# A change to a kernel

A Trainium2 kernel in Tile. Each change is traced through the code before it is run; then its result is given, and at the end why.

## The inputs

From the reference program:

~~~python
D_MODEL = 1024
BATCH = 1
SEQ = 256
DEPTH = 1
N_META = 16
ATTN_HEADS = 4
ATTN_HEAD_DIM = 64
ATTN_VALUE_DIM = 2 * ATTN_HEAD_DIM
ATTN_WIDTH = ATTN_HEADS * ATTN_VALUE_DIM
CONV_WIDTH = D_MODEL - ATTN_WIDTH
CONV_K = 3
MIX_WIDTH = ATTN_WIDTH + CONV_WIDTH
IN_PROJ_WIDTH = 3 * ATTN_WIDTH + 3 * CONV_WIDTH
N_EXPERTS = 16
EC_CAPACITY_FACTOR = 2
D_FF_EXPERT = 2 * D_MODEL
ROPE_THETA = 10000.0
Q_BLOCK = 128
NORM_EPS = 1e-6
N_BRANCHES = 4
BRANCH_WIDTH = 512
D_FF = 4 * D_MODEL
DN_HEADS = 4
DN_HEAD_DIM = 128
DN_CONV = 4
DN_CHUNK = 64
MLA_HEADS = 4
MLA_Q_RANK = 256
MLA_KV_RANK = 128
MLA_NOPE = 128
MLA_ROPE = 64
MLA_V = 128
MLA_QK_DIM = MLA_NOPE + MLA_ROPE
SG_GROUPS = 4
SG_GROUP_DIM = 128
SG_CHUNK = 128
FOX_HEADS = 4
FOX_HEAD_DIM = 128
D_IN = sum(IN_SPLITS)
_drawn_inputs = setup_inputs
def setup_inputs(seed=0):
    out = dict(first_inputs(seed))
    for name, value in second_inputs(seed + 1).items():
        if name != "x":
            out[name + "_2"] = value
    return out
def setup_inputs(seed=0):
    import zlib
    import numpy as np
    out = dict(_drawn_inputs(seed))
    spreads = {}
    factors = {'lambda_q1': 8.0,
     'attn_subln_g': 3.729,
     'ffn_norm_g': 3.964,
     'mla_q_norm_g_2': 6.351,
     'mla_kv_norm_g_2': 3.432,
     'mla_qk_q_g_2': 6.075,
     'mla_qk_k_g_2': 6.016,
     'fox_q_norm_g_2': 4.181,
     'fox_k_norm_g_2': 4.613,
     'dn_out_norm_g_2': 3.466,
     'sg_v_norm_g_2': 4.938,
     'sg_b_s_2': 3.411}
    for name, (base, spread) in spreads.items():
        noise = np.random.default_rng([zlib.crc32(name.encode()), seed]).standard_normal(out[name].shape)
        drawn = base * np.exp(spread * noise) if base else spread * noise
        out[name] = __import__('jax').numpy.asarray(drawn.astype(out[name].dtype))
    for name, factor in factors.items():
        out[name] = (out[name] * factor).astype(out[name].dtype)
    return out
~~~

## The kernel

This version passes the check below. Parts that the changes do not touch are left out, as marked.

~~~python
from contextlib import ExitStack, nullcontext
import numpy as np
import concourse.bass as bass
import concourse.tile as tile
from concourse import mybir
F32 = mybir.dt.float32
F32R = mybir.dt.float32r
BF = mybir.dt.bfloat16
I32 = mybir.dt.int32
AF = mybir.ActivationFunctionType
ALU = mybir.AluOpType
AX = mybir.AxisListType
PSUM = bass.MemoryType.PSUM
EPS = 1e-6
NE = 16
CAP = 34
# ... lines 17 to 19 left out
CONST = {}
def _consts():
    f = np.float32
    out, at = [], 0
    def put(name, a):
        nonlocal at
        a = np.asarray(a, f)
        full = np.zeros((128, a.shape[1]), f)
        full[: a.shape[0]] = a
        CONST[name] = (at, a.shape[1], a.shape[0])
        out.append(full)
        at += a.shape[1]
# ... lines 32 to 47 left out
    return np.concatenate(out, axis=1)
# ... lines 49 to 51 left out
def persistent(g, ctx):
# ... lines 53 to 55 left out
    g.cst = ctx.enter_context(tc.tile_pool(name="cst", bufs=1))
    g.ident = g.cst.tile([128, 128], F32, name="ident")
# ... lines 58 to 70 left out
def load_ident(g):
    at, n, _ = CONST["ident"]
    g.nc.scalar.dma_start(g.ident, g.I["consts"][:, at : at + n])
def load_const(g, pool, name, tag=None, dma=None):
    at, n, rows = CONST[name]
# ... lines 76 to 80 left out
        self.tiles, self.per, self.cols = tiles, per, cols
# ... lines 82 to 100 left out
def load2(g, src, loads=1):
    nc = g.nc
    r = buffer(g)
    if r.shape[1] == 4096:
        for i in range(loads):
            cs = slice(i * 4096 // loads, (i + 1) * 4096 // loads)
# ... lines 107 to 116 left out
def chunk(g, src, a, b, cols=False, rv=None):
    rv = load(g, src, a, b) if rv is None else rv
    if cols:
        n, per = 2, b // 2
        xs = [rv[:, :, i * per : i * per + per] for i in range(2)]
    else:
        per = max(1, a // 2)
        n = a // per
        xs = [rv[:, i * per : i * per + per] for i in range(n)]
    hs, ls = zip(*(split(g, x)[:2] for x in xs))
# ... lines 127 to 152 left out
def block1(g):
    tc, nc, I = g.tc, g.nc, g.I
# ... lines 155 to 160 left out
    px = cM.enter_context(tc.tile_pool(name="px", bufs=1, side="right"))
# ... lines 162 to 169 left out
    qT = px.tile([128, 4, L1], F32, tag="qT", name="qT")
    kT = px.tile([128, 4, L1], F32, tag="kT", name="kT")
    with ExitStack() as cA:
        sm = cA.enter_context(tc.tile_pool(name="sm1", bufs=4))
        pA = cA.enter_context(tc.tile_pool(name="pA", bufs=1))
# ... lines 175 to 190 left out
        at = CONST["rot"][0]
# ... lines 192 to 207 left out
        R = pA.tile([128, L1], F32, name="R")
        R2 = pA.tile([128, L1], F32, name="R2")
        ones = pA.tile([128, 128], F32, name="ones1")
# ... lines 211 to 226 left out
        def turn(i, before):
# ... lines 228 to 317 left out
        def softmax_T(s, rows):
            nm = sm.tile([128, 2], F32, tag="nm", name="nm")
            nc.vector.tensor_reduce(nm[:rows], s[:rows, :, :L1], axis=AX.X, op=ALU.max, negate=True)
            e = wA.tile([128, 2, L1], F32, tag="e", name="e")
            sums = sm.tile([128, 2], F32, tag="sums", name="sums")
# ... lines 323 to 420 left out
        def late_loads():
            nc.sync.dma_start(gw, I["w_router"][0].rearrange("(k p) e -> p k e", p=128))
            for t, n in ((trif, "tri"), (g.iota, "iota")):
                at, cols, rows = CONST[n]
# ... lines 425 to 491 left out
                        atth = px.tile([128, 4, L1], F32R, tag="qT", name="atth")
# ... lines 493 to 514 left out
    g.rx = rx = g.cl.enter_context(tc.tile_pool(name="rx", bufs=1, **tw))
# ... lines 516 to 519 left out
    g.S = rx.tile([128, 2, 8, CAP], F32R, name="S")
# ... lines 521 to 523 left out
    with ExitStack() as c1:
        pB = c1.enter_context(tc.tile_pool(name="pB", bufs=1, **tw))
# ... lines 526 to 534 left out
        tri = pB.tile([128, 128], BF, name="tri")
        trim = pB.tile([16, MR], BF, name="trim")
        one = pB.tile([128, 128], BF, name="one")
# ... lines 538 to 543 left out
        four = pB.tile([128, NE], F32, name="four")
# ... lines 545 to 561 left out
        for c in range(4):
            cs = slice(c * 256, c * 256 + 256)
# ... lines 564 to 616 left out
        with tc.issue_after(ins.ins):
            nc.vector.tensor_copy(g.h[:, :, cs], p.rearrange("p (t f) -> p t f", t=2))
        ins = nc.scalar.activation(aff, z, AF.Exp)
        with tc.issue_after(ins.ins):
            nc.scalar.activation(x2[:, cs], pm[:MR, :256], AF.Copy)
        nc.vector.tensor_reduce(st, aff, axis=AX.X, op=ALU.add)
# ... lines 623 to 626 left out
        for i, (rows, col) in enumerate(TT):
            ins = nc.tensor.transpose(affT_p[:NE, col : col + rows], aff[:rows, i], g.ident[:rows, :rows])
# ... lines 629 to 640 left out
        nc.scalar.activation(selm.rearrange("p (o t) -> p o t", o=3), mb(affT[:, 0:16], 3), AF.Relu, scale=-1.0)
        p = pt.tile([128, 512], F32, tag="pt", name="sel_p")
        for i, (rows, col) in enumerate(TT):
# ... lines 644 to 646 left out
            nc.tensor.transpose(p[:rows, i * NE : i * NE + NE], src, g.ident[:NE, :NE])
# ... lines 648 to 652 left out
        for i in range(2):
# ... lines 654 to 657 left out
            ins = nc.tensor.matmul(o, tri, st3[:, i], start=False, stop=True)
# ... lines 659 to 665 left out
        ph = c1.enter_context(tc.tile_pool(name="hs", bufs=2, side="right", **tw))
        for i in range(2):
            a = rt.tile([128, 1024], F32R, tag=f"hh{i}", name=f"hh{i}")
            b = rt.tile([128, 1024], F32R, tag=f"hl{i}", name=f"hl{i}")
            hs = ph.tile([128, 1024], F32, tag="hs", name="hs")
            with tc.issue_after(late):
                nc.scalar.activation(a, g.h[:, i], AF.Copy, scale=r[:, i : i + 1])
            with tc.issue_after(late):
                nc.scalar.activation(hs, g.h[:, i], AF.Copy, scale=r[:, i : i + 1])
            nc.gpsimd.tensor_tensor(b, hs, a.bitcast(F32), op=ALU.subtract)
# ... lines 676 to 678 left out
        ml = slice(32, 48)
# ... lines 680 to 683 left out
        nc.gpsimd.tensor_tensor(g.hm[ml], x2[ml], g.hm[ml].bitcast(F32), op=ALU.subtract)
def places(g, hf):
    nc = g.nc
    es = slice(hf * 8, hf * 8 + 8)
    io = g.iota.rearrange("p (o c) -> p o c", o=1)
    ps = g.pos[:, :, es].rearrange("p t (e o) -> p t e o", o=1)
    for i in range(3):
        rows = MR if i == 2 else 128
        nc.vector.tensor_tensor(
            g.Sm if i == 2 else g.S[:, i],
            io[:rows].to_broadcast([rows, 8, CAP]),
            ps[:rows, i].to_broadcast([rows, 8, CAP]),
            op=ALU.is_equal,
        )
def weigh(g, hf):
    es = slice(hf * 8, hf * 8 + 8)
    for i in range(2):
        ins = g.nc.gpsimd.tensor_tensor(
            g.Sg[:, i, :, 0:CAP],
            g.S[:, i].bitcast(F32),
            g.aff[:, i, es].rearrange("p (e o) -> p e o", o=1).to_broadcast([128, 8, CAP]),
# ... lines 705 to 707 left out
def gather(g, ps):
    nc = g.nc
    parts = [(h[i], g.S[:, i]) for i in range(2) for h in (g.hh, g.hl)] + [(g.hm, g.Sm)]
    for k in range(8):
        p = ps.tile([128, 512], F32, tag="mt", name="gat_p")
        o = p[:, : 8 * CAP]
        for n, (h, S) in enumerate(parts):
            nc.tensor.matmul(
                o, h.rearrange("t (c p k) -> t c k p", c=4, k=2)[:, k // 2, k % 2], S.rearrange("p e c -> p (e c)"),
# ... lines 717 to 724 left out
def moe(g, pc):
    tc, nc, I = g.tc, g.nc, g.I
    HALF = (slice(0, 64), slice(64, 128))
    with ExitStack() as c:
# ... lines 729 to 734 left out
        for e in range(g.NEXP):
# ... lines 736 to 747 left out
            for i in range(2):
                for n in range(2):
                    nc.tensor.matmul(
                        sT_p[HALF[n], i * 128 : i * 128 + 128], g.Sg[:, i, e % 8], g.ident, start=True, stop=True
# ... lines 752 to 756 left out
            for nm, weights in (("g", I["w_gate"]), ("u", I["w_up"])):
                p = ps.tile([128, 2, 512], F32, tag="p" + nm, bufs=1, name="p" + nm)
                for c in range(4):
                    rows = weights[0, e, c * 256 : c * 256 + 256]
                    for k, w in enumerate(load2(g, rows.rearrange("(p k) f -> p (k f)", k=2))):
# ... lines 762 to 764 left out
                for fh in range(2):
                    s = wk.tile([128, 512], F32, tag="s", name="s" + nm)
                    if nm == "g":
# ... lines 768 to 772 left out
                    for j in range(4):
                        nc.tensor.transpose(pt[:, j * 128 : j * 128 + 128], sv[:, j], g.ident)
                    if nm == "g":
# ... lines 776 to 787 left out
            if final:
                g.hp = [ps.tile([128, 2, 512], F32, tag=t, bufs=1, name="h_sum") for t in ("pg", "pu")]
                for i in range(2):
                    for n in range(2):
                        nc.tensor.matmul(
                            g.hp[i][:, n], g.ident, g.h[:, i, n * 512 : n * 512 + 512], start=True, stop=False
                        )
            py = ps.tile([128, 512], F32, tag="py", bufs=2, name="py")
            for q in range(4):
                rows = I["w_down"][0, e, q * 512 : q * 512 + 512].rearrange("(p k) f -> p (k f)", k=4)
                for i, w in enumerate(load2(g, rows, 2 if e == g.NEXP - 1 and q == 3 else 1)):
# ... lines 799 to 807 left out
                        pn[n], sT[HALF[n], i * 128 : i * 128 + 128], ys[HALF[n]], start=not final, stop=True
                    )
                for n in range(0 if final else 2):
                    d = g.h[:, i, n * 512 : (n + 1) * 512]
                    g.lastv = nc.vector.tensor_tensor(d, pn[n], d, op=ALU.add)
        if g.W[3]:
            keep_warm(g, g.W[3], ins, ps.tile([128, 512], F32, tag="mt", name="warm"))
    return q2
BIG = 1.0e30
def _consts2():
    f = np.float32
    out, at = [], 0
    def put(name, a):
        nonlocal at
        a = np.asarray(a, f)
        CONST[name] = (at + CONSTS1.shape[1], a.shape[1], 128)
        out.append(np.broadcast_to(a, (128, a.shape[1])))
        at += a.shape[1]
    i = np.arange(128)
    r, c = i[:, None], i[None, :]
# ... lines 828 to 838 stand in the diff
    put("inv", inv[None, :])
    return np.concatenate(out, axis=1)
CONSTS = np.ascontiguousarray(np.concatenate([CONSTS1, _consts2()], axis=1))
def params2(g, pool):
    nc, I = g.nc, g.I
    q = Ctx()
    q.todo = []
    def dma(*a):
        q.todo.append(a)
    def row(name, src, n):
        t = pool.tile([128, n], F32, name="r_" + name)
        dma(t, src.broadcast_to([128, n]))
        return t
    q.inv = load_const(g, pool, "inv", dma=dma)
    q.tri0 = load_const(g, g.rt, "tri", tag="hh1", dma=dma)
    q.rows = g.rt.tile([98, 128], F32, tag="hl0", name="p_rows")
    nc.gpsimd.memset(q.rows, 0.0)
    q.vec = pool.tile([128, 98], F32, name="p_vec")
    q.n = 0
    def vec(src):
# ... lines 859 to 893 left out
def params2_calc(g, q, pw, pw2):
# ... lines 895 to 897 left out
    nc.tensor.transpose(pw[:, 0:98], q.rows, g.ident[:98, :98])
    nc.vector.tensor_copy(q.vec, pw[:, 0:98])
    for t, c in ((q.cw, 0.5), (q.og, 0.5), (q.gq, msc), (q.gqr, msc), (q.fqg, 128 ** -0.5)):
        nc.vector.tensor_scalar(t, t, c, None, op0=ALU.mult)
    for gi in range(4):
        nc.tensor.transpose(pw2[:, gi * 128 : gi * 128 + 128], q.sgw[:, gi], g.ident)
    nc.vector.tensor_tensor(q.wsT, v4(pw2), mb(q.tri0), op=ALU.mult)
# ... lines 905 to 911 left out
    nc.vector.tensor_scalar(n, ang, float(1.0 / (2 * np.pi)), magic, op0=ALU.mult, op1=ALU.add)
    nc.vector.tensor_scalar(n, n, -magic, None, op0=ALU.add)
    c1 = 6.28125
    rest = 2 * np.pi - c1
    c2 = float((np.array([rest], np.float32).view(np.uint32) & np.uint32(0xFFFFF000)).view(np.float32)[0])
    c3 = float(np.float32(rest - c2))
# ... lines 918 to 923 left out
    nc.vector.tensor_scalar(n, n, -1.0, float(np.pi / 2), op0=ALU.mult, op1=ALU.add)
    nc.scalar.activation(q.cos, n, AF.Sin)
def hb(ap, n=4):
    rows = ap.shape[0]
    return ap.rearrange("p (h o) -> p h o", o=1).to_broadcast([rows, n, 128])
def mb(ap, n=4):
    rows, c = ap.shape
    return ap.rearrange("p (o c) -> p o c", o=1).to_broadcast([rows, n, c])
def v4(ap, n=4):
    return ap.rearrange("p (h c) -> p h c", h=n)
BANK = dict(pj="pj", ml="pj", tr="pt", dl="pd", sg="pt", at="pa", ao="pa")
BANK["as"] = "pa"
BANKS = dict(pj=3, pt=2, pd=1, pa=2)
WORK = dict(
    cu="dnu", su="dnu", cc="c1k", ae="c1k", mr="c1k", sy="c1k", so="c1k", aT="pT", hdn="hd", hml="hd", hfx="hd", hsg="hd"
)
WORKS = dict(dnu=2, c1k=2, pT=2, hd=2)
def block2(g, q):
    tc, nc, I = g.tc, g.nc, g.I
    TS = [slice(0, 128), slice(128, 256)]
    tw = dict(reuse_waits="tile")
    g.cm.close()
    g.cl.close()
    g.slots = []
    with ExitStack() as c0:
        sm = c0.enter_context(tc.tile_pool(name="sm2", bufs=3, **tw))
# ... lines 950 to 954 left out
        px = c1.enter_context(tc.tile_pool(name="px2", bufs=1, **tw))
        xh = px.tile([128, 8, 256], F32R, name="x2h")
        xl = px.tile([128, 8, 256], F32R, name="x2l")
        def to_T(hn, gain, xh, xl, ptp, ks=range(8)):
            done = []
            for k in ks:
                p = ptp("nT_p")
                for t in range(2):
                    nc.tensor.transpose(p[:, TS[t]], hn[t][:, k * 128 : (k + 1) * 128], g.ident)
                a = nc.scalar.activation(xh[:, k], p[:, :256], AF.Copy, scale=gain[:, k : k + 1])
                b = nc.vector.scalar_tensor_tensor(
                    xl[:, k], p[:, :256], gain[:, k : k + 1], xh[:, k].bitcast(F32), op0=ALU.mult, op1=ALU.subtract
# ... lines 967 to 976 left out
        for t in range(2):
            for n in range(2):
                ns = slice(n * 512, n * 512 + 512)
# ... lines 980 to 994 left out
        def bank(role, name):
            tag = BANK[role]
            return pq[tag].tile([128, 512], F32, tag=tag, name=name)
        ms = tn.tile([128, 2, 2], F32, tag="pos", name="fms")
        nc.vector.tensor_reduce(ms, ss, axis=AX.X, op=ALU.add)
# ... lines 1000 to 1012 left out
        with tc.issue_after(v.ins):
            for n in range(2):
                ns = slice(n * 512, n * 512 + 512)
                for t in range(2):
                    nc.vector.tensor_scalar(hn[t][:, ns], ys[t][:, ns], r[:, 1, t : t + 1], None, op0=ALU.mult)
        for k in range(0, 8, 2):
            with tc.issue_after(a.ins):
                a, v = to_T(hn, q.n1, xh, xl, lambda nm: bank("tr", nm), (k, k + 1))[-1]
# ... lines 1021 to 1029 left out
        def tick(n=g.TK):
            while n and live:
# ... lines 1032 to 1036 left out
                live.append(t) if t is not g.first else live.insert(g.FP, t)
# ... lines 1038 to 1046 left out
        def proj_A(col, n, done, ticks=g.TK):
            for c in range(0, n, 256):
                wh, wl = chunk(g, W[:, col + c : col + c + 256].rearrange("(k p) f -> p k f", p=128), 8, 256, cols=True)
                for j in range(2):
                    p = bank("pj", "pA_p")
                    o = p[:, :256]
                    js = slice(j * 128, j * 128 + 128)
# ... lines 1054 to 1056 left out
                        nc.tensor.matmul(o, wl[:, k, js], xh[:, k], start=False, stop=(k == 7))
                    done(c // 128 + j, o)
                    tick(ticks)
        def proj_B(col, n, ready=None):
            ps = [bank("pj", "pB_p") for _ in range(2)]
            for kh in range(2):
                wh, wl = ready[kh] if ready else chunk(
                    g, W[kh * 512 : kh * 512 + 512, col : col + n].rearrange("(k p) f -> p k f", p=128), 4, n
                )
                for k2 in range(2):
                    for t in range(2):
                        o = ps[t][:, :n]
                        for kk in (2 * k2, 2 * k2 + 1):
                            K = kh * 4 + kk
                            nc.tensor.matmul(o, xh[:, K, TS[t]], wh[:, kk], start=(K == 0), stop=False)
                            nc.tensor.matmul(o, xh[:, K, TS[t]], wl[:, kk], start=False, stop=False)
                            nc.tensor.matmul(o, xl[:, K, TS[t]], wh[:, kk], start=False, stop=(K == 7))
                    tick()
            return ps
        pm = c1.enter_context(tc.tile_pool(name="mg2", bufs=1))
        mg = pm.tile([128, 8, 256], F32, name="merged")
# ... lines 1078 to 1085 stand in the diff
        pD = c1.enter_context(tc.tile_pool(name="pD", bufs=1))
        pS = c1.enter_context(tc.tile_pool(name="pS", bufs=1))
        w2 = c1.enter_context(tc.tile_pool(name="w2", bufs=2))
        def new_branch():
            return (
                pb.tile([128, 4, 256], F32R, tag="brh", name="brh"),
                pb.tile([128, 4, 256], F32R, tag="brl", name="brl"),
            )
        def slot(tag, shape, dt=F32):
            return pS.tile(shape, dt, tag=tag, name="s" + tag)
        def work(role, shape, name):
            tag = WORK[role]
            return w2.tile(shape, F32, tag=tag, bufs=WORKS[tag], name=name)
        def heads(role, nm):
            return work(role, [128, 4, 128], nm)
        def junk(n):
            return pS.tile([128, n], BF, tag="junk", name="junk")
        def row_rstd(x, n, width, norm):
            sq = junk(width)
            ss = sm.tile([128, n], F32, tag=f"rrs{n}", name="rr_ss")
            for i in range(n):
                nc.scalar.activation(sq, x[:, i], AF.Square, accum_out=ss[:, i : i + 1])
            return rstd(g, sm, ss, 128, n, norm, tag=f"rr{n}")
        def heads_T(dst, src, gain, tsl):
            n = src.shape[1]
            p = bank("tr", "hT_p")
            for h in range(n):
                nc.tensor.transpose(p[:, h * 128 : h * 128 + 128], src[:, h], g.ident)
            pv = p[:, : n * 128].rearrange("p (h c) -> p h c", h=n)
            if gain is None:
# ... lines 1116 to 1126 left out
        qT = pD.tile([128, 4, 256], F32, tag="sC", name="dn_qT")
        kT = pD.tile([128, 4, 256], F32, tag="sA", name="dn_kT")
        vT = pD.tile([128, 4, 256], F32, tag="sB", name="dn_vT")
        def conv_silu(dst, blk, p):
# ... lines 1131 to 1133 left out
            c = work("cc", [128, 256], "dn_c")
# ... lines 1135 to 1141 left out
        abk = [pD.tile([128, 456], F32, name=f"abk{t}") for t in range(2)]
        od = [None]
        def delta():
            gg = pD.tile([128, 2, 4], F32, name="dn_g")
            beta = pD.tile([128, 2, 4], F32, name="dn_beta")
            nea = pD.tile([128, 4], F32, name="dn_nea")
# ... lines 1148 to 1156 left out
            yield
            gp = bank("dl", "g_p")
            for t in range(2):
                nc.tensor.matmul(gp[:, t * 4 : t * 4 + 4], q.bt, gg[:, t], start=True, stop=True)
                nc.tensor.matmul(gp[:, 8 + t * 4 : 12 + t * 4], q.bo, gg[:, t], start=True, stop=True)
                for c in range(2):
                    at = 16 + 8 * t + 4 * c
                    nc.tensor.matmul(gp[:, at : at + 4], q.half[:, c], gg[:, t], start=True, stop=True)
            gcs = pD.tile([128, 2, 4], F32, name="gcs")
            nc.vector.tensor_copy(gcs, v4(gp[:, 0:8], 2))
            egc = pD.tile([128, 2, 4], F32, name="egc")
            nc.scalar.activation(egc, v4(gp[:, 0:8], 2), AF.Exp)
            ekd = pD.tile([128, 2, 4], F32, name="ekd")
            nc.vector.tensor_tensor(ekd, v4(gp[:, 8:16], 2), gcs, op=ALU.subtract)
            nc.scalar.activation(ekd, ekd, AF.Exp)
            glb = pD.tile([128, 4, 4], F32, name="glb")
            nc.scalar.activation(glb, v4(gp[:, 16:32], 4), AF.Exp)
            bw = pD.tile([128, 2, 4], F32, name="bw")
            nc.vector.tensor_tensor(bw, beta, egc, op=ALU.mult)
            yield
            khT = pD.tile([128, 2, 4, 128], F32, name="khT")
            kw = pD.tile([128, 2, 4, 128], F32, name="kw")
            kd = pD.tile([128, 2, 4, 128], F32, name="kd")
# ... lines 1180 to 1191 stand in the diff
                    nc.tensor.transpose(p[:, h * 128 : h * 128 + 128], fn(h), g.ident)
                return v4(p)
            for t in range(2):
                p = four_T(lambda h: kT[:, h, TS[t]], "k_p")
                kh = heads("hdn", "kh")
                r = row_rstd(p, 4, 128, 1.0)
                nc.vector.tensor_tensor(kh, p, hb(r), op=ALU.mult)
                yield
                nc.vector.tensor_tensor(kw[:, t], kh, hb(bw[:, t]), op=ALU.mult)
                nc.gpsimd.tensor_tensor(kd[:, t], kh, hb(ekd[:, t]), op=ALU.mult)
                p = four_T(lambda h: kh[:, h], "kh_p")
                nc.scalar.activation(khT[:, t], p, AF.Copy)
                yield
                p = four_T(lambda h: vT[:, h, TS[t]], "v_p")
                nc.vector.tensor_tensor(vb[:, t], p, hb(beta[:, t]), op=ALU.mult)
                yield
            qsq = pD.tile([128, 4, 256], F32, tag="sA", name="q_sq")
            nc.scalar.activation(qsq, qT, AF.Square)
            qp = bank("dl", "qss_p")
            for t in range(2):
                for h in range(4):
                    nc.tensor.matmul(
                        qp[:, t * 4 + h : t * 4 + h + 1], qsq[:, h, TS[t]], q.ones[:, 0:1], start=True, stop=True
                    )
            rq = rstd(g, sm, qp[:, 0:8], 128, 8, 1.0, tag="rq")
# ... lines 1217 to 1224 stand in the diff
                R = bank("dl", "R_p")
# ... lines 1226 to 1295 stand in the diff
            S = None
            for c in range(4):
                t, ro = c // 2, slice(64 * (c % 2), 64 * (c % 2) + 64)
                cs = slice(64 * c, 64 * c + 64)
                vn = mk("e2" if c % 2 else "e3")
                if S is None:
                    nc.vector.tensor_copy(vn[ro], vb[ro, t])
                else:
                    p = bank("dl", "wS_p")
                    for h in range(4):
                        nc.tensor.matmul(
                            p[ro, h * 128 : h * 128 + 128], kw[:, t, h, ro], S[:, h], start=True, stop=True
                        )
                    nc.vector.tensor_tensor(vn[ro], vb[ro, t], v4(p)[ro], op=ALU.subtract)
                    yield
                if c < 3:
                    p = bank("dl", "dS_p")
                    for h in range(4):
                        nc.tensor.matmul(
                            p[:, h * 128 : h * 128 + 128], kd[ro, t, h], vn[ro, h], start=True, stop=True
                        )
                    Sn = mk("e0" if c % 2 else "e1")
                    if S is None:
                        nc.scalar.activation(Sn, v4(p), AF.Copy)
                    else:
                        nc.gpsimd.tensor_tensor(Sn, S, hb(glb[:, c]), op=ALU.mult)
                        nc.vector.tensor_tensor(Sn, v4(p), Sn, op=ALU.add)
                    yield
                p = bank("dl", "o_p")
                for h in range(4 if S is not None else 0):
                    hs = slice(h * 128, h * 128 + 128)
# ... lines 1327 to 1333 stand in the diff
                yield
        zs = [None, None]
        def dn_out(br):
            bh, bl = br
            for t in range(2):
                o = od[0][:, t]
                r = row_rstd(o, 4, 128, 128)
                y = heads("hdn", "dn_o2")
                nc.vector.tensor_tensor(y, o, hb(r), op=ALU.mult)
                nc.vector.tensor_tensor(y, y, v4(zs[t]), op=ALU.mult)
                yield
                p = bank("tr", "dnT_p")
                for h in range(4):
                    nc.tensor.transpose(p[:, h * 128 : h * 128 + 128], y[:, h], g.ident)
                nc.scalar.activation(bh[:, :, TS[t]], v4(p), AF.Copy, scale=q.og)
                nc.vector.scalar_tensor_tensor(
                    bl[:, :, TS[t]], v4(p), q.og, bh[:, :, TS[t]].bitcast(F32), op0=ALU.mult, op1=ALU.subtract
                )
                yield
        def attention(qk, vv, bias, br):
            bh, bl = br
            for h in range(4):
                es = []
                for t in range(2):
                    n = 128 * (t + 1)
                    s = bank("as", "s_p")
                    pairs = qk(h)
                    for i, (a, b) in enumerate(pairs):
                        nc.tensor.matmul(
                            s[:, :n], a[:, TS[t]], b[:, :n], start=(i == 0), stop=(i == len(pairs) - 1)
# ... lines 1364 to 1373 left out
                yield
                pp = bank("at", "pT_p")
                nc.tensor.transpose(pp[:, 0:128], es[0][:, 0:128], g.ident)
                nc.tensor.transpose(pp[:, 128:256], es[1][:, 0:128], g.ident)
                nc.tensor.transpose(pp[:, 256:384], es[1][:, 128:256], g.ident)
                pT = work("aT", [128, 384], "pT")
                nc.scalar.activation(pT, pp[:, 0:384], AF.Copy)
                yield
                o = bank("ao", "oT_p")
# ... lines 1383 to 1386 left out
                nc.vector.tensor_tensor(bl[:, h], o[:, :256], bh[:, h].bitcast(F32), op=ALU.subtract)
                yield
        def rope(dst, src, n, t):
            cs = mb(q.cos[:, t], n)
            sn = mb(q.sin[:, t], n)
            a, b = src[:, :, 0:32], src[:, :, 32:64]
            for lo, x, y, op in ((0, a, b, ALU.subtract), (32, b, a, ALU.add)):
                tm = pS.tile([128, n, 32], F32, tag=f"rtm{n}", name="r_tm")
                d = dst[:, :, lo : lo + 32]
                nc.vector.tensor_tensor(d, x, cs, op=ALU.mult)
# ... lines 1397 to 1399 left out
        def latent_c():
            ml.cTh = slot("vn", [128, 3, 256], F32R)
            ml.cTl = slot("gu", [128, 3, 256], F32R)
            for t in range(2):
# ... lines 1404 to 1412 left out
                yield
                p = bank("tr", "cT_p")
                for j in range(3):
                    nc.tensor.transpose(p[:, j * 128 : j * 128 + 128], y[:, j * 128 : j * 128 + 128], g.ident)
                for j in range(3):
                    gn = q.mq[:, j : j + 1] if j < 2 else q.mkv
                    o = p[:, j * 128 : j * 128 + 128]
                    nc.scalar.activation(ml.cTh[:, j, TS[t]], o, AF.Copy, scale=gn)
                    nc.vector.scalar_tensor_tensor(
                        ml.cTl[:, j, TS[t]], o, gn, ml.cTh[:, j, TS[t]].bitcast(F32), op0=ALU.mult, op1=ALU.subtract
                    )
                yield
        def latent_q():
# ... lines 1426 to 1428 left out
            for t in range(2):
                qs = slot("fB1", [128, 4, 192])
                for i, (a, b) in enumerate(((0, 384), (384, 768))):
                    p = bank("ml", "uq_p")
                    o = p[:, : b - a]
                    for k in range(2):
                        nc.tensor.matmul(o, ml.cTh[:, k, TS[t]], wh[:, k, a:b], start=(k == 0), stop=False)
                        nc.tensor.matmul(o, ml.cTh[:, k, TS[t]], wl[:, k, a:b], start=False, stop=False)
                        nc.tensor.matmul(o, ml.cTl[:, k, TS[t]], wh[:, k, a:b], start=False, stop=(k == 1))
                    nc.scalar.activation(qs[:, 2 * i : 2 * i + 2], o.rearrange("p (h c) -> p h c", h=2), AF.Copy)
                r = row_rstd(qs, 4, 192, 192)
                nc.vector.tensor_tensor(
                    qs, qs, r.rearrange("p (h o) -> p h o", o=1).to_broadcast([128, 4, 192]), op=ALU.mult
                )
                qr = work("mr", [128, 4, 64], "ml_qr")
                nc.vector.tensor_tensor(qr, qs[:, :, 128:192], mb(q.gqr), op=ALU.mult)
                qr2 = work("mr", [128, 4, 64], "ml_qr2")
                rope(qr2, qr, 4, t)
                heads_T(ml.qnT, qs[:, :, 0:128], q.gq, TS[t])
                heads_T(ml.qrT, qr2.rearrange("p (a b) c -> p a (b c)", b=2), None, TS[t])
                yield
        def latent_k():
# ... lines 1451 to 1455 left out
            for t in range(2):
                kn = heads("hml", "ml_kn")
                for i in range(2):
                    p = bank("ml", "ukv_p")
                    ns = slice(i * 512, i * 512 + 512)
                    nc.tensor.matmul(p, ml.cTh[:, 2, TS[t]], wh[:, 0, ns], start=True, stop=False)
                    nc.tensor.matmul(p, ml.cTh[:, 2, TS[t]], wl[:, 0, ns], start=False, stop=False)
                    nc.tensor.matmul(p, ml.cTl[:, 2, TS[t]], wh[:, 0, ns], start=False, stop=True)
# ... lines 1464 to 1476 left out
                nc.vector.tensor_tensor(kn, kn, hb(r), op=ALU.mult)
# ... lines 1478 to 1482 left out
                nc.vector.tensor_tensor(
                    k4, mb(y2), r.rearrange("p (h o) -> p h o", o=1).to_broadcast([128, 4, 64]), op=ALU.mult
                )
                heads_T(ml.knT, kn, q.gk, TS[t])
                p = bank("tr", "kT_p")
                for a in range(2):
                    nc.tensor.transpose(
                        p[:, a * 128 : a * 128 + 128], k4[:, 2 * a : 2 * a + 2].rearrange("p b c -> p (b c)"), g.ident
                    )
                for b in range(2):
                    bs = slice(64 * b, 64 * b + 64)
                    nc.scalar.activation(ml.krT[bs, b::2, TS[t]], v4(p[bs, :256], 2), AF.Copy)
                yield
        def latent():
            yield from latent_c()
            yield from latent_q()
            yield from latent_k()
# ... lines 1500 to 1505 left out
        lf = pD.tile([128, 2, 4], F32, name="lf")
        def fox_qk(col, dst, gn):
            ps = proj_B(col, 512)
            for t in range(2):
                s = heads("hfx", "fx_s")
                p = v4(ps[t])
                r = row_rstd(p, 4, 128, 128)
                nc.vector.tensor_tensor(s, p, hb(r), op=ALU.mult)
                heads_T(dst, s, gn, TS[t])
        def fox_v():
            ps = proj_B(4552, 256)
            for t in range(2):
                nc.scalar.activation(fx.v[:, t, 0:2], v4(ps[t][:, :256], 2), AF.Copy)
            ps = proj_B(4808, 260)
            for t in range(2):
                nc.scalar.activation(fx.v[:, t, 2:4], v4(ps[t][:, :256], 2), AF.Copy)
# ... lines 1522 to 1524 left out
        def forget(br):
            cp = bank("as", "cum_p")
            nc.tensor.matmul(cp[:, 0:4], q.tri, lf[:, 0], start=True, stop=True)
            nc.tensor.matmul(cp[:, 4:8], q.ones, lf[:, 0], start=True, stop=False)
            nc.tensor.matmul(cp[:, 4:8], q.tri, lf[:, 1], start=False, stop=True)
            nF = pD.tile([128, 2, 4], F32, name="nF")
            nc.vector.tensor_copy(nF, v4(cp[:, 0:8], 2))
            yield
            B = [slot("fB0", [128, 4, 128]), slot("fB1", [128, 4, 256])]
            for ct in range(2):
                dg = heads("hfx", "fdg")
                nc.gpsimd.tensor_tensor(dg, mb(g.ident), hb(nF[:, ct]), op=ALU.mult)
                p = bank("as", "nF_p")
                nc.tensor.matmul(p, q.ones, dg.rearrange("p h c -> p (h c)"), start=True, stop=True)
                for t in range(ct, 2):
                    d = B[t][:, :, ct * 128 : ct * 128 + 128]
                    nc.vector.tensor_tensor(d, v4(p), hb(nF[:, t]), op=ALU.subtract)
# ... lines 1542 to 1710 left out
        if True:
# ... lines 1712 to 1725 left out
            def ff1(f):
                wh, wl = chunk(g, I["w_ff1_2"][0, :, f * 256 : f * 256 + 256].rearrange("(k p) f -> p k f", p=128), 8, 256, cols=True)
                hs = []
# ... lines 1729 to 1745 left out
            hs = ff1(0)
# ... lines 1747 to 1756 left out
            for f in range(16):
# ... lines 1758 to 1772 left out
                hs = nxt
# ... lines 1774 to 1778 left out
def body(tc, I, out, dbg=None, hin=None, nexp=NE, N1=5, N2=2, N3=1, W=1447106000, NH=112290033, HF=24, PT=2, LEAD=2, NA=0, TK=3, FP=1, SB=2, RAW2=3, H1=1, W0=16060600):
# ... lines 1780 to 1783 left out
    g.tc, g.nc, g.I, g.out, g.dbg, g.NEXP, g.BRB = tc, tc.nc, I, out, dbg, nexp, 1
    g.nslot1, g.nslot2, g.nslot3 = N1, N2, N3
    with ExitStack() as ctx:
        persistent(g, ctx)
        pc = ctx.enter_context(tc.tile_pool(name="pc2", bufs=1))
        g.cm, g.cl = ExitStack(), ExitStack()
# ... lines 1790 to 1799 left out
        else:
            with ExitStack() as cw:
                pp = cw.enter_context(tc.tile_pool(name="psw", bufs=1, space=PSUM))
                pw = [pp.tile([128, 512], F32, name=f"ws_p{i}") for i in range(2)]
# ... lines 1804 to 1824 left out
    arrays, I = {}, {}
# ... lines 1826 to 1828 left out
        I[name] = nc.dram_tensor(f"in_{name}_dram", a.shape, mybir.dt.from_np(a.dtype), kind="ExternalInput").ap()
# ... lines 1830 to 1834 left out
~~~

## The check

Each version is built for the chip and then run in the instruction-level simulator with its race detector on. The run must end, and the outputs must be finite and agree with the reference within bounds. A version can fail by a data race, a semaphore race, a deadlock, NaN or inf, wrong values, a read of memory that it has not written, or a refusal by the build. The simulator fills memory that was never written with NaN and refuses most reads of bytes that still belong to an earlier tile. Tile gives a tile its slot at its first write; tiles of one tag take their slots in the order in which the code first writes them, while other ready work may be reordered; a deadlock over slots is found when the kernel is built.

## Change 1, to the kernel above

~~~diff
--- before.py
+++ after.py
@@ -828,11 +828,14 @@
     same = lambda n: (r // n) == (c // n)
     put("bt", (r <= c) & same(64))
     put("bo", same(64))
-    put("mL", np.where((r > c) & same(64), 0.0, BIG))
-    put("mU", np.where((r <= c) & same(64), 0.0, -BIG))
-    put("n16", -1.0 * same(16))
-    put("n32", -1.0 * (same(32) & ~same(16)))
-    put("n64", -1.0 * (same(64) & ~same(32)))
+    rr, cc = i[:, None] % 64, i[None, :64]
+    part = lambda n: (rr // n) == (cc // n)
+    put("mL", np.where(rr > cc, 0.0, BIG))
+    put("mU", np.where(rr <= cc, 0.0, -BIG))
+    put("n16", -1.0 * part(16))
+    put("n32", -1.0 * (part(32) & ~part(16)))
+    put("n64", -1.0 * ~part(32))
+    put("id64", rr == cc)
     put("zero", np.zeros((128, 128)))
     put("cm", np.where(c <= r, 0.0, -BIG))
     inv = (f(10000.0) ** (-np.arange(0, 64, 2, dtype=f) / f(64))).astype(f)
@@ -1078,8 +1081,8 @@
         at, end = CONST["tri"][0], CONST["inv"][0]
         cs = pm.tile([128, end - at], F32, name="consts")
         nc.sync.dma_start(cs, I["consts"][:, at:end])
-        for n in ("tri", "ones", "bt", "bo", "mL", "mU", "n16", "n32", "n64", "cm"):
-            setattr(q, n, cs[:, CONST[n][0] - at : CONST[n][0] - at + 128])
+        for n in ("tri", "ones", "bt", "bo", "mL", "mU", "n16", "n32", "n64", "id64", "cm"):
+            setattr(q, n, cs[:, CONST[n][0] - at : CONST[n][0] - at + CONST[n][1]])
         mk2 = cs[:, CONST["zero"][0] - at : CONST["zero"][0] - at + 256]
         pb = c1.enter_context(tc.tile_pool(name="pbr", bufs=2))
         pga = c1.enter_context(tc.tile_pool(name="pga", bufs=2 + 2 * g.LEAD))
@@ -1180,12 +1183,20 @@
             vb = pD.tile([128, 2, 4, 128], F32, name="vb")
             def mk(tag):
                 return pD.tile([128, 4, 128], F32, tag=tag, name="d" + tag)
-            def four(fn, nm):
+            def mkc(tag):
+                return pD.tile([128, 4, 64], F32, tag=tag, name="d" + tag)
+            HALVES = (slice(0, 64), slice(64, 128))
+            def four(fn, nm, turn=False):
                 p = bank("dl", nm)
                 for h in range(4):
-                    l, r = fn(h)
-                    nc.tensor.matmul(p[:, h * 128 : h * 128 + 128], l, r, start=True, stop=True)
-                return v4(p)
+                    for ro in HALVES:
+                        o = p[ro, h * 64 : h * 64 + 64]
+                        if turn:
+                            nc.tensor.matmul(o, fn(h, ro), g.ident[ro, ro], start=True, stop=True)
+                        else:
+                            l, r = fn(h, ro)
+                            nc.tensor.matmul(o, l, r, start=True, stop=True)
+                return v4(p[:, :256])
             def four_T(fn, nm):
                 p = bank("dl", nm)
                 for h in range(4):
@@ -1217,8 +1228,13 @@
             cq = pD.tile([128, 2, 4], F32, name="cq")
             nc.vector.tensor_scalar(cq, v4(rq[:, 0:8], 2), 128 ** -0.5, None, op0=ALU.mult)
             yield
-            MM = pD.tile([128, 2, 4, 128], F32, tag="sA", name="dn_MM")
+            MM = pD.tile([128, 2, 4, 64], F32, tag="sA", name="dn_MM")
             M32, M64 = MM[:, 0], MM[:, 1]
+            AT = pD.tile([128, 2, 4, 64], F32, name="dn_AT")
+            def chunks(x):
+                return lambda h, ro: x[ro, h]
+            def prod(x, y):
+                return lambda h, ro: (x[ro, h], y[ro, h])
             for t in range(2):
                 dg = mk("e0")
                 nc.gpsimd.tensor_tensor(dg, mb(g.ident), hb(gcs[:, t]), op=ALU.mult)
@@ -1226,70 +1242,83 @@
                 nc.tensor.matmul(R, q.ones, dg.rearrange("p h c -> p (h c)"), start=True, stop=True)
                 er = mk("e1")
                 nc.scalar.activation(er, v4(R), AF.Exp)
-                df = mk("e0")
-                nc.vector.tensor_tensor(df, v4(R), hb(gcs[:, t]), op=ALU.subtract)
-                yield
-                D, DT = mk("e2"), mk("e3")
+                df = mkc("e4")
+                for ro in HALVES:
+                    gb = gcs[ro, t].rearrange("p (h o) -> p h o", o=1).to_broadcast([64, 4, 64])
+                    nc.vector.tensor_tensor(df[ro], v4(R)[ro, :, ro], gb, op=ALU.subtract)
+                yield
+                D, DT = mkc("e2"), mkc("e3")
                 nc.vector.tensor_tensor(D, df, mb(q.mL), op=ALU.add)
                 nc.gpsimd.tensor_tensor(DT, df, mb(q.mU), op=ALU.add)
                 nc.scalar.activation(D, D, AF.Exp, scale=-1.0)
                 nc.scalar.activation(DT, DT, AF.Exp)
-                G = four(lambda h: (khT[:, t, h], khT[:, t, h]), "G_p")
-                L = mk("L")
+                G = four(lambda h, ro: (khT[:, t, h, ro], khT[:, t, h, ro]), "G_p")
+                L = mkc("L")
                 for h in range(4):
                     nc.vector.scalar_tensor_tensor(
                         L[:, h], G[:, h], beta[:, t, h : h + 1], D[:, h], op0=ALU.mult, op1=ALU.mult
                     )
                 yield
-                A = four(lambda h: (khT[:, t, h], qT[:, h, TS[t]]), "A_p")
-                nc.vector.tensor_tensor(khT[:, t], A, DT, op=ALU.mult)
+                A = four(lambda h, ro: (khT[:, t, h, ro], qT[:, h, TS[t]][:, ro]), "A_p")
+                nc.vector.tensor_tensor(AT[:, t], A, DT, op=ALU.mult)
                 nc.vector.tensor_tensor(qT[:, :, TS[t]], qT[:, :, TS[t]], er, op=ALU.mult)
                 yield
-                p = four_T(lambda h: L[:, h], "U_p")
-                N, M, X = mk("e2"), mk("e3"), mk("X")
+                p = four(chunks(L), "U_p", True)
+                N, M, X = mkc("e2"), mkc("e3"), mkc("X")
                 nc.vector.tensor_tensor(N, p, mb(q.n16), op=ALU.mult)
                 nc.vector.tensor_tensor(M, L, mb(q.n16), op=ALU.mult)
                 nc.gpsimd.tensor_tensor(M32, L, mb(q.n32), op=ALU.mult)
                 nc.gpsimd.tensor_tensor(M64, L, mb(q.n64), op=ALU.mult)
-                nc.vector.tensor_tensor(X, N, mb(g.ident), op=ALU.add)
-                yield
-                N2, M2 = mk("e0"), mk("e1")
-                p = four(lambda h: (N[:, h], M[:, h]), "M2_p")
+                nc.vector.tensor_tensor(X, N, mb(q.id64), op=ALU.add)
+                yield
+                N2, M2 = mkc("e0"), mkc("e1")
+                p = four(prod(N, M), "M2_p")
                 nc.scalar.activation(M2, p, AF.Copy)
-                p = four(lambda h: (M[:, h], N[:, h]), "N2_p")
+                p = four(prod(M, N), "N2_p")
                 nc.scalar.activation(N2, p, AF.Copy)
                 yield
-                p = four(lambda h: (M2[:, h], X[:, h]), "X1_p")
+                p = four(prod(M2, X), "X1_p")
                 nc.vector.tensor_tensor(X, p, X, op=ALU.add)
-                N4, M4 = mk("e2"), mk("e3")
-                p = four(lambda h: (N2[:, h], M2[:, h]), "M4_p")
+                N4, M4 = mkc("e2"), mkc("e3")
+                p = four(prod(N2, M2), "M4_p")
                 nc.scalar.activation(M4, p, AF.Copy)
-                p = four(lambda h: (M2[:, h], N2[:, h]), "N4_p")
+                p = four(prod(M2, N2), "N4_p")
                 nc.scalar.activation(N4, p, AF.Copy)
                 yield
-                p = four(lambda h: (M4[:, h], X[:, h]), "X2_p")
+                p = four(prod(M4, X), "X2_p")
                 nc.vector.tensor_tensor(X, p, X, op=ALU.add)
-                M8 = mk("e1")
-                p = four(lambda h: (N4[:, h], M4[:, h]), "M8_p")
+                M8 = mkc("e1")
+                p = four(prod(N4, M4), "M8_p")
                 nc.scalar.activation(M8, p, AF.Copy)
                 yield
-                p = four(lambda h: (M8[:, h], X[:, h]), "X3_p")
+                p = four(prod(M8, X), "X3_p")
                 nc.vector.tensor_tensor(X, p, X, op=ALU.add)
                 yield
                 for Mo in (M32, M64):
-                    Y, Wm = mk("e0"), mk("e2")
-                    p = four_T(lambda h: X[:, h], "Y_p")
+                    Y, Wm = mkc("e0"), mkc("e2")
+                    p = four(chunks(X), "Y_p", True)
                     nc.scalar.activation(Y, p, AF.Copy)
-                    p = four(lambda h: (Mo[:, h], X[:, h]), "Wm_p")
+                    p = four(prod(Mo, X), "Wm_p")
                     nc.vector.tensor_copy(Wm, p)
                     yield
-                    p = four(lambda h: (Y[:, h], Wm[:, h]), "X4_p")
+                    p = four(prod(Y, Wm), "X4_p")
                     nc.vector.tensor_tensor(X, p, X, op=ALU.add)
                     yield
-                pu = four(lambda h: (X[:, h], vb[:, t, h]), "u_p")
-                pw = four(lambda h: (kw[:, t, h], X[:, h]), "w_p")
-                nc.scalar.activation(vb[:, t], pu, AF.Copy)
-                nc.vector.tensor_copy(kw[:, t], pw)
+                pu = bank("dl", "u_p")
+                for h in range(4):
+                    for ro in HALVES:
+                        nc.tensor.matmul(
+                            pu[ro, h * 128 : h * 128 + 128], X[ro, h], vb[ro, t, h], start=True, stop=True
+                        )
+                nc.scalar.activation(vb[:, t], v4(pu), AF.Copy)
+                pw = [bank(b, "w_p") for b in ("dl", "tr")]
+                for i, ro in enumerate(HALVES):
+                    for h in range(4):
+                        nc.tensor.matmul(
+                            pw[i][:, h * 64 : h * 64 + 64], kw[ro, t, h], X[ro, h], start=True, stop=True
+                        )
+                for i, ro in enumerate(HALVES):
+                    nc.vector.tensor_copy(kw[:, t, :, ro], v4(pw[i][:, :256]))
                 yield
             o_all = pD.tile([128, 2, 4, 128], F32, tag="sB", name="dn_o")
             od[0] = o_all
@@ -1327,7 +1356,7 @@
                     nc.tensor.matmul(p[ro, hs], qT[:, h, cs], S[:, h], start=(h == 0), stop=False)
                 for h in range(4):
                     hs = slice(h * 128, h * 128 + 128)
-                    nc.tensor.matmul(p[ro, hs], khT[ro, t, h, ro], vn[ro, h], start=(S is None), stop=(S is None or h == 3))
+                    nc.tensor.matmul(p[ro, hs], AT[ro, t, h], vn[ro, h], start=(S is None), stop=(S is None or h == 3))
                 nc.vector.tensor_tensor(o_all[ro, t], v4(p)[ro], hb(cq[ro, t]), op=ALU.mult)
                 if c < 3:
                     S = Sn
~~~

### Trace

1. The diff, hunk by hunk.
 - `_consts2`: `mL`, `mU`, `n16`, `n32`, `n64` go from 128 to 64 columns; `id64` (64 columns) is new.
 - `block2`: the `setattr` loop adds `id64` and takes each width from `CONST[n][1]`.
 - `mkc` makes [128, 4, 64] tiles in `pD`; `four` issues eight half matmuls into one `dl` bank (tag `pd`, one buffer), with a `turn` form against `g.ident[ro, ro]`.
 - `MM` becomes [128, 2, 4, 64] in tag `sA`; `AT` is a new tile; `chunks` and `prod` are helpers.
 - The `t` loop: `df` moves from tag `e0` to a new tag `e4`; `D, DT, L, N, M, X, N2...Wm` become half width; `AT` takes what `khT` took; `pu` and `pw` are split by half, `pw[1]` in a `tr` bank (tag `pt`, two buffers).
 - The output loop reads `AT[ro, t, h]` in place of `khT[ro, t, h, ro]`.

2. Constants. `rr` is (128,1), `cc` is (1,64), so `rr > cc` and `part(n)` are (128,64). `-1.0 * ~part(32)` inverts a boolean array first, which gives 0 or -1. Row 70 has rr = 6: `mL` row 70 is 0 for columns 0 to 5 and BIG after, which is row 70 of the old matrix restricted to columns 64 to 127. The old `n64` demanded `same(64)`; here every entry lies inside one chunk. `put` records width `a.shape[1]` = 64 and advances by it, so the later offsets follow. `zero` and `cm` remain adjacent and 128 wide, so `mk2` still spans both.

3. Does `CONST[n][1]` change any other name's width? `bt`, `bo` and `cm` are 128 wide by their expressions. `tri` multiplies `v4(pw2)`, a [128, 4, 128] view, through `mb(q.tri0)`, so it is 128. The definition of `ones` is among the lines left out; its use as the stationary operand for `R`, a 128-partition output, needs 128 columns, and nothing printed suggests another width. The load `cs` covers `tri` up to `inv`, and `id64` lies between, so its bytes are written before use.

4. Space. `cs` loses 640 - 384 = 256 columns, 1024 bytes a partition. `L` and `X` fall from 2048 to 1024 bytes each, if no other tile uses their tags. `e4` adds 1024 and `dn_AT` adds 2*4*64*4 = 2048. The sum is -1024 - 2048 + 1024 + 2048 = 0. `e0` to `e3` keep their 2048 because `mk` still uses those tags, and `sA` keeps 4096 for `kT` and `qsq`. Space closes at no growth.

5. Is `four` legal and complete? For h=0, ro=0:64 the output is `p[0:64, 0:64]`; for h=0, ro=64:128 it is `p[64:128, 0:64]`; the last trip writes `p[64:128, 192:256]`. All 128 partitions of columns 0 to 255 are written, exactly what `v4(p[:, :256])` returns. With `prod`, both operands are [64, 64] on the same partitions 0 or 64, giving tile positions (0,0) and (64,64). The Trainium skill's TensorE page ties row position to the operands' start and column position to the output's start; these agree. In `turn`, `x[ro, h].T @ I` is the transpose; `g.ident[64:128, 64:128]` is itself an identity and starts at 64 like `x`.

6. Does `start=True` on the second half damage the first? Each matmul is a whole group, and by the PSUM page only bits are cleared, never data. The halves also touch quadrants 0, 1 and 2, 3. Nothing accumulates, so this closes.

7. Can (0,0) and (64,64) conflict as two row tiles in one bank? Their row groups differ, so they may overlap in time. The skill's PSUM page quotes a vendor warning that different row tiles must not access one bank at once; its measured conflict is for one bank × quadrant, and it says different quadrants of a bank may be accessed together. Here ro=0:64 always writes quadrants 0 and 1, ro=64:128 quadrants 2 and 3. `pu[ro, ...]` keeps the same pairing. By the measured rule there is no conflict; by the broader vendor sentence there could be. This remains the main doubt.

8. `pw` is the case where both row tiles write all 128 partitions: `kw[ro, t, h]` is [64, 128]. `pw = [bank(b, "w_p") for b in ("dl", "tr")]` gives each half its own bank, so no bank × quadrant is shared between the row tiles. Dangerous shape, separated by that line.

9. Values in the loop. `R[j, h, i]` is gcs of column i, so `df[ro]` from `v4(R)[ro, :, ro]` is gcs_i - gcs_j inside the chunk, shape [64, 4, 64]; `gb` is `gcs[ro, t]` broadcast to [64, 4, 64]. One input is PSUM and one SBUF on VectorE, which the PSUM page permits. Both trips write `df`'s two halves before `D` and `DT` read it whole. `D` masks r > c, `DT` masks r <= c, and BIG through `Exp` gives 0, as before.

10. `G` contracts 128 head dimensions and gives [64, 64] per chunk. `A` uses `khT[:, t, h, ro]` and `qT[:, h, TS[t]][:, ro]`, giving keys on partitions and queries on columns. `AT[:, t]` thus equals the chunk blocks formerly read as `khT[ro, t, h, ro]`. The `qT` multiply by `er` comes after `A_p` in the code, and Tile tracks that write after read. `er` remains a full `mk("e1")`.

11. The inverse: `prod(N, M)` is N.T @ M per chunk. The old operands were zero off the 64-blocks (`same(64)` or a narrower mask), so each old product equals the two chunk products. `X = N + id64` places the identity in each half. `M32` and `M64` are views of `MM`, both written by gpsimd from SBUF before `Wm_p`.

12. Slots. For t=0: e0 goes `dg`, `N2`, `Y`, `Y`; e1 `er`, `M2`, `M8`; e2 `D`, `N`, `N4`, `Wm`, `Wm`; e3 `DT`, `M`, `M4`; e4 `df`. Each tile's last reader stands before the next first write: `D` is last read by `L`, `DT` by `AT`, `er` by the `qT` multiply, `N2` by `N4_p`. For t=1 `dg` follows the last `Y`, read by `X4_p`. Then `vn` and `Sn` take e3, e1, e2, e0 after all readers. No cycle appears.

13. Does the extra `tr` bank risk a slot cycle? `pw[1]` is written and copied out with no `yield` between; `pw[0]` needs the one `pd` slot, freed when the activation has read `pu`. The visible users of `tr` (`heads_T`, `dn_out`, `latent_c`) also finish within one step. The `sg` users are left out; nothing printed holds both `pt` slots across a yield.

14. `u` and `w`. `X[ro, h].T @ vb[ro, t, h]` is [64, 128] on rows ro, and all of `pu` is written before `vb[:, t]` is replaced. All eight `w_p` matmuls precede the copies into `kw[:, t, :, ro]`, so the writes wait for both halves' reads. The two copies cover columns 0:64 and 64:128, the whole [128, 4, 128]. The later `kw[:, t, h, ro]` sees d on partitions and tokens on columns, as formerly.

15. Output loop. For c=0, `AT[0:64, 0, h]`; for c=3, `AT[64:128, 1, h]`: [64, 64], same partitions as `vn[ro, h]`. Both `t` slices are fully written first. The start flags are unchanged.

16. Weighing. Arithmetic, coverage, slots and space close. The riskiest access is the pair of half matmuls in one bank, closed by `o = p[ro, h * 64 : h * 64 + 64]`, which keeps the row tiles in different quadrants; a stricter bank rule would make it a data race. The forecast is that the version passes.

Verdict before the run: it passes the check (chance of passing: 84 in 100).

### Result

The version passed the check. It also gave the right result on a Trainium2 chip.

## Why change 1 passed

A near version failed with a data race:

~~~text
PsumBankConflict: PSUM bank conflict (core 0): PE WRITE(w_p_6532) and the earlier PE WRITE(w_p_6532) both use PSUM bank 5, partitions 0-31, and nothing orders them: the earlier instruction is PE instruction #4204 and engine PE is only synchronized with PE instructions through #4197. PSUM collision: two Tensor Engine matmuls from different row tiles (stationary operands at SBUF partitions 0 and 64, tiling mode 64x128) write the same PSUM bank quadrant (partitions 0-127 and 0-127) without ordering. The PE array runs different row tiles of one tiling mode concurrently; on trn2 this is NRT error 1004 (PSUM_COLLISION) at 4 or more fp32 columns per matmul and silently wrong sums at 1-2 columns.
[cut]
~~~

From that version to this one:

~~~diff
--- before.py
+++ after.py
@@ -1312,11 +1312,12 @@
                         )
                 nc.scalar.activation(vb[:, t], v4(pu), AF.Copy)
-                pw = bank("dl", "w_p")
-                for h in range(4):
-                    for ro in HALVES:
+                pw = [bank(b, "w_p") for b in ("dl", "tr")]
+                for i, ro in enumerate(HALVES):
+                    for h in range(4):
                         nc.tensor.matmul(
-                            v4(pw)[:, h, ro], kw[ro, t, h], X[ro, h], start=True, stop=True
+                            pw[i][:, h * 64 : h * 64 + 64], kw[ro, t, h], X[ro, h], start=True, stop=True
                         )
-                nc.vector.tensor_copy(kw[:, t], v4(pw))
+                for i, ro in enumerate(HALVES):
+                    nc.vector.tensor_copy(kw[:, t, :, ro], v4(pw[i][:, :256]))
                 yield
             o_all = pD.tile([128, 2, 4, 128], F32, tag="sB", name="dn_o")
~~~

The place most likely to break is the `w_p` product. Its operands `kw[ro, t, h]` and `X[ro, h]` start at SBUF partition 0 or 64, so the two halves are different row tiles, while each output covers all 128 partitions. The near version wrote both into one `pw = bank("dl", "w_p")`. The message names that pair: two PE writes of `w_p`, stationary operands at partitions 0 and 64, tiling mode 64x128, same bank and quadrants, nothing ordering them.

The rule comes from the message and the Trainium skill's PSUM page: matmuls from different row tiles of one tiling mode may run concurrently and must not write one bank × quadrant without ordering. Tile gives two TensorE instructions queue order only, which does not cover this case.

Here `pw = [bank(b, "w_p") for b in ("dl", "tr")]` gives each half its own bank, and `v4(pw[i][:, :256])` copies each into its own columns of `kw`.

The other half products share a bank safely: `o = p[ro, h * 64 : h * 64 + 64]` and `pu[ro, ...]` put the first half in partitions 0 to 63 and the second in 64 to 127, hence different quadrants. In the kernel before the change, `kw[:, t, h]` used all 128 rows as one row tile, so the hazard was absent.

The trace in hindsight. Step 8 decided it: both row tiles write all 128 partitions, and separate banks keep them apart. Step 7 closed the companion case by quadrant. Its open doubt, that the broader vendor sentence might forbid one bank altogether, is settled for these shapes by the checker's pass and the correct chip run. Step 16 calls the shared-bank pair the riskiest, though the near version failed at `w_p`, which step 8 had already closed. The space sum recounts to zero: -1024 - 2048 + 1024 + 2048. Step 3 partly inferred the width of `ones`, and step 13 left the `sg` users of tag `pt` open, both on left-out lines. Step 13's list of visible `tr` users also omits `to_T` and `latent_k`, which hold no bank across a yield either, so its conclusion stands.

To carry over. When a matmul is split along its contraction rows into halves at partitions 0 and 64, check where each half writes: halves that cover the same output partitions need separate PSUM banks or a wait or an explicit drain between them, while halves in different quadrants may share one.
